# A change to a kernel

A Trainium2 kernel in raw Bass. Each change is traced through the code before it is run; then its result is given, and at the end why.

## The inputs

From the reference program:

~~~python
D_MODEL = 1024
BATCH = 1
SEQ = 512
DEPTH = 1
NSA_HEADS = 8
NSA_KV_GROUPS = 2
NSA_HEAD_DIM = 64
NSA_WIDTH = NSA_HEADS * NSA_HEAD_DIM
NSA_KV_WIDTH = NSA_KV_GROUPS * NSA_HEAD_DIM
CMP_LEN = 32
CMP_STRIDE = 16
CMP_HIDDEN = 256
SEL_BLOCK = 64
SEL_TOPN = 16
WINDOW = 512
Q_BLOCK = 128
ROPE_THETA = 500000.0
ROPE_DIM = NSA_HEAD_DIM // 4
RET_HEADS = 4
RET_QK_DIM = 128
RET_V_DIM = 256
RET_QK_WIDTH = RET_HEADS * RET_QK_DIM
RET_V_WIDTH = RET_HEADS * RET_V_DIM
RET_CHUNK = 128
RET_ROPE_BASE = 10000.0
RMS_EPS = 1e-6
GN_EPS = 1e-6
PROJ_SIZES = (
    NSA_WIDTH,
    NSA_KV_WIDTH,
    NSA_KV_WIDTH,
    NSA_KV_WIDTH,
    NSA_KV_WIDTH,
    NSA_KV_WIDTH,
    NSA_KV_WIDTH,
    NSA_HEADS * 3,
    NSA_WIDTH,
    RET_QK_WIDTH,
    RET_QK_WIDTH,
    RET_V_WIDTH,
    RET_V_WIDTH,
    D_MODEL,
    D_MODEL,
)
PROJ_TOTAL = sum(PROJ_SIZES)
D_MIX = 2 * D_MODEL
ATTN_WIDTH = D_MIX // 2
SB_HEAD_DIM = 64
SB_HEADS = ATTN_WIDTH // SB_HEAD_DIM
SB_BLOCK = 128
def setup_inputs(seed=0):
    out = dict(first_inputs(seed))
    for name, value in second_inputs(seed + 1).items():
        if name != "x":
            out[name + "_2"] = value
    return out
def setup_inputs(seed=0):
    import zlib
    import numpy as np
    out = dict(_drawn_inputs(seed))
    spreads = {}
    factors = {'b_nsa_gate': 7.661,
     'cmp_pe_k': 8.0,
     'cmp_pe_v': 8.0,
     'ffn1_pre_g_2': 5.284,
     'ffn1_post_g_2': 7.416,
     'mix_pre_g_2': 3.578,
     'conv_b_2': 4.508,
     'd_skip_2': 24.848,
     'ssd_norm_g_2': 6.818,
     'attn_norm_g_2': 7.096,
     'mix_post_g_2': 4.838,
     'xa_pre_g_2': 5.901,
     'mem_g_2': 3.881,
     'xa_post_g_2': 23.727,
     'ffn2_pre_g_2': 105.152,
     'ffn2_post_g_2': 198.532}
    for name, (base, spread) in spreads.items():
        noise = np.random.default_rng([zlib.crc32(name.encode()), seed]).standard_normal(out[name].shape)
        drawn = base * np.exp(spread * noise) if base else spread * noise
        out[name] = __import__('jax').numpy.asarray(drawn.astype(out[name].dtype))
    for name, factor in factors.items():
        out[name] = (out[name] * factor).astype(out[name].dtype)
    return out
~~~

## The kernel

This version passes the check below. Parts that the changes do not touch are left out, as marked.

~~~python
import itertools
from contextlib import ExitStack
import numpy as np
import concourse.bass as bass
from concourse import mybir
F32 = mybir.dt.float32
F32R = mybir.dt.float32r
ACT = mybir.ActivationFunctionType
ALU = mybir.AluOpType
AX = mybir.AxisListType.X
P = 128
S = 512
SC = S // P
# ... lines 14 to 21 left out
NSA_HEADS, NSA_GROUPS, DH = 8, 2, 64
NSA_PAIRS = NSA_HEADS // 2
NSA_SCALE = DH ** -0.5
# ... lines 25 to 27 left out
SB_PAIRS = 8
SSD_HEADS, SSD_P, SSD_N = 16, 64, 128
# ... lines 30 to 33 left out
XA_HEADS, XA_DH = 4, 256
# ... lines 35 to 40 left out
PARAMS = [("g_pre", DK), ("g_post", DK), ("g_ffn1_pre", DK), ("g_ffn1_post", DK), ("g_mix_pre", DK),
          ("g_attn", DK), ("g_ssd", DK), ("g_mix_post", DK), ("g_xa_pre", DK), ("g_mem", DK),
          ("g_xa_post", DK), ("g_ffn2_pre", DK), ("g_ffn2_post", DK), ("conv_b", CONV_TILES),
          ("conv_w", CONV_K * CONV_TILES), ("d_skip", DK), ("gate_b", 24), ("dt_b", SSD_HEADS),
          ("a_log", SSD_HEADS), ("pe_k", 32), ("pe_v", 32)]
# ... lines 46 to 51 left out
CONSTS = [("ident", P), ("ones", P), ("ones_ret", P), ("nsa_rot", P), ("causal", P), ("sb_mask", P),
          ("upper_incl", P), ("later", P), ("cmp_mask", SC * 32), ("cmp_keep", SC * 32)]
# ... lines 54 to 102 left out
OUT2 = [("a", m) for m in range(5)] + [("s", m) for m in range(5)] + [(half, m) for m in range(5, DK) for half in "as"]
BRANCH = {"out1": 0, "ffn1_down": 1, "out2": 2, "xa_o": 3, "ffn2_down": 4}
assert SLOT0["xa_v"] % 2 == 0 and HI_RING % 2 == 0 and RAW_RING % 2 == 0
ROWS = {n: j for j, n in enumerate(("pre", "post0", "post0_late", "pre0", "post1", "post1_late", "pre1", "attn", "ssd0",
# ... lines 107 to 125 left out
def tokens(h):
    return slice(h * HALF, (h + 1) * HALF)
def chunks(h):
    return slice(0, SC) if h is None else slice(h * SC // 2, (h + 1) * SC // 2)
def square_at(name, m, h):
    return m if h != 1 else DK + m - (DK - TAIL[name])
def wait_apart(eng, sem, value, seen):
    eng.wait_ge(sem, value)
    eng.sem_inc(seen, 1)
class Chain:
    def __init__(self, eng, sem):
        self.eng, self.sem, self.k = eng, sem, 0
# ... lines 138 to 141 left out
def block_program(nc, xT, mem_t, w_all, params, consts, rope, decay, w_gate, w_dt, w1k, w1v, w2k, w2v, out_t):
    ctx = ExitStack()
    with ctx:
        sems = {}
        def sem(name):
            if name not in sems:
                sems[name] = ctx.enter_context(nc.semaphore(name))
            return sems[name]
# ... lines 150 to 167 left out
        def place(name, shape, off, dt=F32):
            size = int(np.prod(shape[1:])) * 4
            assert arena0 + off * 1024 + size <= arena_end, (name, off, size, (arena_end - arena0) / 1024)
            return nc.alloc_sbuf_tensor_at(name, shape, dt, offset=arena0 + int(off * 1024))
# ... lines 172 to 174 left out
        def const(name):
            return CO[:, CCOL[name][0]:CCOL[name][1]]
        ACC = [ctx.enter_context(nc.psum_tensor(f"acc{b}", [P, S], F32)) for b in range(2)]
        PS = [ctx.enter_context(nc.psum_tensor(f"bank{b}", [P, S], F32)) for b in range(6)]
# ... lines 179 to 194 left out
        W2 = {"k": place("cmp_w2_k", [P, 2, DH], 101), "v": place("cmp_w2_v", [P, 2, DH], 101.5)}
        KCT = place("cmp_keys", [P, 2, 32], 112)
        VCT = place("cmp_values", [P, 2, DH], 112.25)
# ... lines 198 to 229 left out
        MGL = place("merged_lo", [P, 8, S], 32, F32R)
        MGH = place("merged_hi", [P, 8, S], 74, F32R)
        AH = place("ffn_hi", [P, FK, S], 32, F32R)
        AL = place("ffn_lo", [P, FK, S], 76, F32R)
        QKV = place("sb_qkv", [P, SB_RING * 3, S], 32)
        OSB = place("sb_out", [P, 8, S], 80)
        BVT = place("sb_v_tokens", [P, SC, P], 123)
        ATQ = place("sb_out_square", [P, S], 125)
        SBT = place("sb_weights_t", [P, 5, S], 104)
        SBV = place("sb_suffixed", [P, 3, S], 96)
        OSH = [place("sb_hi_a", [P, 2, S], 123, F32R), place("sb_hi_b", [P, 3, S], 56, F32R),
               place("sb_hi_c", [P, 4, S], 32, F32R)]
        OSL = place("sb_lo", [P, 8, S], 80, F32R)
        XB = place("ssd_xbc", [P, 8, S], 56)
        ZS = place("ssd_z", [P, 8, S], 32)
        XT = place("ssd_x_late", [P, 4, S], 72)
        BTK = place("ssd_b_tokens", [P, 2, SC, P], 96)
        CBM = place("ssd_cb", [P, 2, SC, P], 100)
# ... lines 248 to 254 stand in the diff
        WDR = place("dt_w_raw", [P, DK, SSD_HEADS], 111.5)
        WDH = place("dt_w_hi", [P, DK, SSD_HEADS], 112, F32R)
        WDL = place("dt_w_lo", [P, DK, SSD_HEADS], 112.5, F32R)
        DTX = place("dt_in", [P, SC, SSD_HEADS], 113.5)
        DTL = place("dt_log", [P, SC, SSD_HEADS], 113.75)
        DT = place("dt", [P, SC, SSD_HEADS], 114)
        ADT = place("a_dt", [P, SC, SSD_HEADS], 114.25)
        DEND = place("decay_to_end", [P, SC, SSD_HEADS], 114.5)
        CDEC = place("chunk_decay", [P, SC, SSD_HEADS], 114.75)
        EAL = place("a_exp", [P, SSD_HEADS], 113)
        YSH = [place("ssd_hi_a", [P, 4, S], 64, F32R), place("ssd_hi_b", [P, 4, S], 72, F32R)]
        YSL = [place("ssd_lo_a", [P, 4, S], 16, F32R), place("ssd_lo_b", [P, 4, S], 24, F32R)]
        XQ = place("xa_q", [P, 8, S], 32)
        XKT = place("xa_k", [P, 8, MEM], 48)
        MR = place("mem_raw", [P, DK, MEM], 48)
        MH = place("mem_hi", [P, DK, MEM], 96, F32R)
        ML = place("mem_lo", [P, DK, MEM], 104, F32R)
        MSQ = place("mem_square_sum", [P, MEM], 112)
# ... lines 273 to 278 left out
        CNM = place("xa_neg_max", [P, SC], 114.25)
        CSU = place("xa_sums", [P, SC], 114.5)
        CSR = place("xa_sum_recip", [P, SC], 114.75)
        ident, ones, ones_ret = const("ident"), const("ones"), const("ones_ret")
# ... lines 283 to 290 left out
        s_rsum, s_rroot = sem("row_summed"), sem("row_rooted")
# ... lines 292 to 313 left out
        def hidden_keys(b):
            return const("sb_mask").unsqueeze(1).broadcast_to([P, 1 if b < 2 else 2, P])
        def row_exp(n):
            return EV[:, n % 2, :]
# ... lines 318 to 340 left out
        def _(sp):
# ... lines 342 to 359 left out
            load_x(5, 6, 7)
            sp.dma_start(CO[:], consts).then_inc(s_in, 16)
            load_stage("nsa_rope", 3, 4)
            sp.dma_start(ROPE_N[:], rope[:, 0:2, :]).then_inc(s_in, 16)
            sp.dma_start(WGR[:], w_gate).then_inc(s_in, 16)
            load_stage("nsa_rope", 4)
            sp.dma_start(ROPE_R[:], rope[:, 2:4, :]).then_inc(s_late["rope_ret"], 16)
            load_stage("nsa_plain")
            for t in ("k", "v"):
                sp.dma_start(W1[t][:], w1k if t == "k" else w1v).then_inc(s_late["cmp_w"], 16)
                sp.dma_start(W2[t][:], w2k if t == "k" else w2v).then_inc(s_late["cmp_w"], 16)
            for name in ("ret_in", "z_ret", "z_nsa", "merge", "out1", "ffn1_up",
                         "ffn1_down", "sb_qkv", "sb_mix", "ssd_z", "out2", "xa_q", "xa_k", "xa_v", "xa_o", "ffn2_up",
                         "ffn2_down"):
                load_stage(name)
            for h in range(2):
                for k in range(DK):
                    sp.wait_ge(s_x, (8 + h) * DK + k + 1)
                    sp.dma_start(out_t[:, k, tokens(h)], X[:, k, tokens(h)]).then_inc(s_out, 16)
# ... lines 379 to 385 stand in the diff
                pool.wait_ge(sem("ret_decayed"), h * SC)
                pool.dma_start(RDEC[:], decay[:, h, :]).then_inc(s_late["decay"], 16)
            def residual_squares(b):
                for h in range(2):
                    for k in range(DK):
                        n, cols = (2 * b + h) * DK + k, tokens(h)
                        wait_apart(pool, s_asq, n + 1, sem("pool_seen"))
                        if k == 0:
                            nc.gpsimd.tensor_copy(SSQ[:, cols], SQB[:, 0, cols]).then_inc(s_aadd, 1)
                        else:
                            pool.wait_ge(s_aadd, n)
                            nc.gpsimd.tensor_tensor(SSQ[:, cols], SSQ[:, cols], SQB[:, k % 2, cols], ALU.add).then_inc(
                                s_aadd, 1)
            residual_squares(0)
            residual_squares(1)
            pool.dma_start(WDR[:], w_dt).then_inc(s_late["dt_w"], 16)
            def keep_later(view, op, blocks):
                return nc.gpsimd.affine_select(out=view, in_=view, compare_op=op, fill=0.0, base=0,
                                               pattern=[[0, blocks], [1, P]], channel_multiplier=-1)
            def attn_square(p):
                wait_apart(pool, sem("attn_squared"), p + 1, sem("pool_seen"))
                if p == 0:
                    nc.gpsimd.tensor_copy(SSQ[:], ATQ[:]).then_inc(sem("attn_added"), 1)
                else:
                    pool.wait_ge(sem("attn_added"), p)
# ... lines 411 to 423 stand in the diff
                    if n:
                        pool.wait_ge(s_rsum, ROWS["ssd0"] + 1)
                    nc.gpsimd.tensor_copy(SSQ[:], SQ[:, n % 2, :]).then_inc(s_yadd, 1)
# ... lines 427 to 442 stand in the diff
            pool.dma_start(MR[:], mem_t).then_inc(s_late["mem"], 16)
            for k in range(DK):
                wait_apart(pool, s_msq, k + 1, sem("pool_seen"))
                if k == 0:
                    nc.gpsimd.tensor_copy(MSQ[:], SQ[:, 0, 0:MEM]).then_inc(s_madd, 1)
                else:
                    pool.wait_ge(s_madd, k)
                    nc.gpsimd.tensor_tensor(MSQ[:], MSQ[:], SQ[:, k % 2, 0:MEM], ALU.add).then_inc(s_madd, 1)
            residual_squares(2)
            residual_squares(3)
        @block.scalar
        def _(act):
            A = nc.scalar.activation
            nc.scalar.sem_inc(sem("sb_out"), 1)
            def split_hi(c):
                nb = WIDTH[c]
                act.wait_ge(s_raw[c % RAW_RING], 16 * (c // RAW_RING + 1))
                if c >= HI_RING:
                    act.wait_ge(s_used, c - HI_RING + 1)
                A(WH[:, c % HI_RING, 0:nb * P], WR[:, c % RAW_RING, 0:nb * P], ACT.Copy).then_inc(s_hi, 1)
# ... lines 463 to 478 left out
            def product_hi(j, dst, n=S):
                act.wait_ge(s_pr, j + 1)
                A(dst, PR[:, j % 2, 0:n], ACT.Copy).then_inc(s_ph, 1)
# ... lines 482 to 484 left out
            def row_root(name, bank=5, dim=D, at=chunks(None)):
                act.wait_ge(s_rsum, ROWS[name] + 1)
                A(RQ[:, at], PS[bank][:, at], ACT.Sqrt, scale=1.0 / dim, bias=EPS).then_inc(s_rroot, 1)
            def squared(name, m, h=None):
                cols = slice(0, S) if h is None else tokens(h)
# ... lines 490 to 493 left out
            def gained(name, gain, m, h=None):
                cols = slice(0, S) if h is None else tokens(h)
                bank = acc_bank(name, m) if h is None else tail_bank(name, m, h)
                ins = A(FO[:, m, cols], bank[:, cols], ACT.Copy, scale=par(gain, m))
# ... lines 498 to 525 left out
            def boundary(b, name, gain, next_gain, following):
                slots = tail_slots(name)
                row_root(f"post{b}", at=chunks(0))
                for h in range(2):
                    for k in range(DK):
                        n, cols = (2 * b + h) * DK + k, tokens(h)
                        act.wait_ge(s_x, n + 1)
                        A(HH[:, k, cols], X[:, k, cols], ACT.Copy, scale=par(next_gain, k)).then_inc(s_bh, 1)
# ... lines 534 to 551 left out
                act.wait_ge(s_spread, ROWS[f"pre{b}"] + 1)
                A(RP[:], PS[3][:], ACT.Copy).then_inc(s_rp, 1)
            def plain(name, dst, n=S):
                stage(name, lambda t: A(dst[:, t, :], acc(name, t)[:, 0:n], ACT.Copy).then_inc(s_acc, 1))
            def start_hi(*ks):
                for k in ks:
                    act.wait_ge(s_xin[k], 16 if k else 32)
                    A(HH[:, k, :], X[:, k, :], ACT.Copy, scale=par("g_pre", k)).then_inc(s_bh, 1)
# ... lines 560 to 575 left out
            A(WGH[:], WGR[:], ACT.Copy).then_inc(sem("gate_w_hi"), 1)
            row_root("pre")
            def nsa_rope_tile(t):
# ... lines 579 to 581 left out
                A(ev("nsa_rope", t), acc("nsa_rope", t), ACT.Copy).then_inc(s_acc, 1)
# ... lines 583 to 586 left out
            act.wait_ge(s_spread, ROWS["pre"] + 1)
            A(RP[:], PS[4][:], ACT.Copy).then_inc(s_rp, 1)
# ... lines 589 to 595 left out
            A(IDR[:], ident, ACT.Copy)
            A(CAR[:], const("causal"), ACT.Copy)
            A(CMR[:], const("cmp_mask"), ACT.Copy).then_inc(sem("nsa_masks"), 1)
# ... lines 599 to 602 left out
            def ret_in_leaves(p, s):
# ... lines 604 to 609 left out
                A(dst, ACC[(TILE0["ret_in"] + s) % 2][:], ACT.Copy).then_inc(s_acc, 1)
            for p in range(NSA_PAIRS):
                for i in range(SC):
                    u, kw = p * SC + i, (i + 1) * P
                    act.wait_ge(sem("nsa_sel_max"), u + 1)
                    for hh in range(2):
                        A(PB[:, hh, 0:kw], PS[hh][:, 0:kw], ACT.Exp, bias=NM[:, 2 + hh:3 + hh], scale=NSA_SCALE,
                          accum_out=SU[:, 2 + hh:3 + hh])
                    act.wait_ge(sem("nsa_win_max"), u + 1)
                    for hh in range(2):
                        A(PB[:, 2 + hh, 0:kw], PS[2 + hh][:, 0:kw], ACT.Exp, bias=NM[:, 4 + hh:5 + hh], scale=NSA_SCALE,
                          accum_out=SU[:, 4 + hh:5 + hh])
                    for hh in range(2):
                        ins = A(PC[:, hh, 0:N_CMP], PS[4][:, 32 * hh:32 * hh + N_CMP], ACT.Exp, bias=NM[:, hh:hh + 1],
                                scale=NSA_SCALE)
                    ins.then_inc(sem("nsa_exp"), 1)
                    act.wait_ge(sem("nsa_sel_turned"), u + 1)
                    for hh in range(2):
                        ins = A(PTS[:, hh, 0:i + 1, :], PS[hh][:, 0:kw].rearrange("p (c t) -> p c t", t=P), ACT.Copy)
# ... lines 629 to 631 left out
                    elif p:
                        act.wait_ge(sem("nsa_pv"), p * SC)
                        A(OA[:, p - 1, :], PS[5][:], ACT.Copy).then_inc(sem("nsa_out"), 1)
# ... lines 635 to 637 left out
            A(OA[:, NSA_PAIRS - 1, :], PS[5][:], ACT.Copy).then_inc(sem("nsa_out"), 1)
            ret_in_leaves(NSA_PAIRS - 1, 3)
            act.wait_ge(sem("ret_roped"), 2 + 8)
            for h in range(RET_HEADS):
# ... lines 642 to 644 left out
                for e in range(2):
                    A(ORT[:, h * 2 + e, :], PS[3 + e][:], ACT.Copy).then_inc(sem("ret_out"), 1)
                split_hi(SLOT0["z_ret"] + 2 * h + AHEAD)
                act.wait_ge(sem("ret_var"), h + 1)
                A(TA[:], PS[1][:], ACT.Sqrt, bias=EPS).then_inc(sem("ret_root"), 1)
# ... lines 650 to 659 left out
            def merge_tile(t):
# ... lines 661 to 663 left out
                else:
                    act.wait_ge(s_acc, TILE0["merge"] + t)
                    A(ev("merge", t), acc("merge", t), ACT.Copy).then_inc(s_acc, 1)
# ... lines 667 to 677 left out
                        A(ev(up, t), ev(up, t), ACT.Silu).then_inc(sem("gate_made"), 1)
                stage(up, tile, 2, s_acc)
                branch(f"ffn{n}_down", f"g_ffn{n}_post")
            ffn(1)
            boundary(1, "ffn1_down", "g_ffn1_post", "g_mix_pre", "sb_qkv")
            base = SLOT0["sb_qkv"]
            for s in range(COUNT["sb_qkv"]):
                if s >= 2:
                    split_hi(base + s + AHEAD)
                if s == 3:
                    act.wait_ge(s_late["dt_w"], 16)
                    A(WDH[:], WDR[:], ACT.Copy).then_inc(sem("dt_w_hi"), 1)
                    A(EAL[:], par("a_log", 0, SSD_HEADS), ACT.Exp).then_inc(sem("a_exp"), 1)
                if s == 9:
                    act.wait_ge(sem("dt_in"), 1)
                    A(DTL[:], DTX[:], ACT.Abs).then_inc(sem("dt_log"), 1)
                    act.wait_ge(sem("dt_log"), 1)
                    A(DTL[:], DTL[:], ACT.Exp, scale=-1.0).then_inc(sem("dt_log"), 1)
                    act.wait_ge(sem("dt_log"), 2)
# ... lines 697 to 702 stand in the diff
                A(sb_tmp(b), PS[b][:], ACT.Abs).then_inc(sem("sb_log"), 1)
            def sb_neg_exp(p, b):
                act.wait_ge(sem("sb_log"), sb_step(p, "abs", b))
                A(sb_tmp(b), sb_tmp(b), ACT.Exp, scale=-1.0).then_inc(sem("sb_log"), 1)
            def sb_log(p, b):
                act.wait_ge(sem("sb_log"), sb_step(p, "exp", b))
                A(sb_tmp(b), sb_tmp(b), ACT.Ln, bias=1.0).then_inc(sem("sb_log"), 1)
            def sb_exp(p, b):
                if p == 0 and b == 0:
                    act.wait_ge(sem("sb_last_keys"), 1)
                act.wait_ge(sem("sb_scanned"), p * 5 + b + 1)
                A(sb_tmp(b), sb_suffixed(b), ACT.Exp, scale=-1.0).then_inc(sem("sb_exp"), 1)
            def sb_turned(p, b):
                act.wait_ge(sem("sb_turned"), p * 5 + b + 1)
                A(SBT[:, b, :], PS[b][:], ACT.Copy).then_inc(sem("sb_early_t"), 1)
            def out_square(p):
                if p:
                    act.wait_ge(sem("attn_added"), p)
                act.wait_ge(sem("sb_out"), p + 2)
# ... lines 722 to 729 left out
            def chain_to_log(p, slots):
                nonlocal nxt
                for what, b in SB_ORDER:
                    if (what, b) == ("log", 0) and p:
                        act.wait_ge(sem("sb_pv"), p)
                        A(OSB[:, p - 1, :], PS[5][:], ACT.Copy).then_inc(sem("sb_out"), 1)
# ... lines 736 to 744 left out
            for p in range(SB_PAIRS):
# ... lines 746 to 749 left out
                if p + 1 < SB_PAIRS:
# ... lines 751 to 755 left out
            act.wait_ge(sem("sb_pv"), SB_PAIRS)
            A(OSB[:, SB_PAIRS - 1, :], PS[5][:], ACT.Copy).then_inc(sem("sb_out"), 1)
            out_square(SB_PAIRS - 1)
            for t in range(4, CONV_TILES):
                conv_silu(t)
            for g in range(2):
                act.wait_ge(sem("ssd_bt"), g + 1)
                A(BTK[:, g], PS[3 + g][:].rearrange("p (c n) -> p c n", c=SC), ACT.Copy).then_inc(sem("ssd_b_tokens"), 1)
            def z_silu(t):
                act.wait_ge(s_acc, TILE0["ssd_z"] + t + 1)
                A(ZS[:, t, :], ZS[:, t, :], ACT.Silu).then_inc(sem("z_silu"), 1)
            z_silu(0)
            row_root("attn", 1)
            split_hi(nxt)
            nxt += 1
            act.wait_ge(s_spread, ROWS["attn"] + 1)
            A(ATTN_RS, PS[2][:], ACT.Copy).then_inc(sem("mixer_rstd"), 1)
            split_hi(nxt)
            nxt += 1
# ... lines 775 to 784 stand in the diff
                    act.wait_ge(s_yadd, n - 1)
                A(SQ[:, n % 2, :], ssd_x(n), ACT.Square).then_inc(s_ysq, 1)
# ... lines 787 to 792 stand in the diff
                    y_square(n - 1)
                if n == 5:
                    row_root("ssd0", 3, D // 2)
                if n == 6:
                    act.wait_ge(s_spread, ROWS["ssd0"] + 1)
                    A(SSD_RS, ACC[(TILE0["out2"] + 1) % 2][:], ACT.Copy).then_inc(sem("mixer_rstd"), 1)
                for name in MIXER.get(n, ()):
                    mixer_hi(name)
                split_hi(nxt)
                nxt += 1
                if n < 7:
                    decay_exps(n + 1)
                for u in {0: (1, 2), 2: (3, 4), 4: (5, 6), 5: (7,)}.get(n, ()):
                    z_silu(u)
            y_square(7)
            split_hi(nxt)
            row_root("ssd1", 1, D // 2)
            for name in MIXER[8]:
                mixer_hi(name)
# ... lines 812 to 831 left out
            for t in range(XA_K_TILES):
# ... lines 833 to 836 left out
                A(XKT[:, t, :], acc("xa_k", t)[:, 0:MEM], ACT.Copy).then_inc(s_acc, 1)
            def xa_exps(h):
                act.wait_ge(sem("xa_max"), h + 1)
                for i in range(SC):
                    A(CP[:, i, :], PS[1 + i // 2][:, (i % 2) * MEM:(i % 2 + 1) * MEM], ACT.Exp,
                      bias=CNM[:, i:i + 1], scale=XA_DH ** -0.5, accum_out=CSU[:, i:i + 1]).then_inc(sem("xa_exp"), 1)
            def xa_softmax(h):
# ... lines 844 to 847 left out
                A(CVT[:, h % 2], acc("xa_v", h)[:].rearrange("p (c f) -> p c f", c=2), ACT.Copy).then_inc(s_acc, 1)
                split_hi(c + 1 + AHEAD)
            def xa_head(h, more):
                for mc in range(2):
                    act.wait_ge(sem("xa_turned"), h * 2 + mc + 1)
                    A(CPT[:, mc, :], PS[3 + mc][:], ACT.Copy).then_inc(sem("xa_probs_t"), 1)
# ... lines 854 to 868 left out
        def _(dve):
# ... lines 870 to 872 left out
            V.sem_inc(s_fsq, EV_RING)
            V.sem_inc(sem("ret_roped"), 2)
            V.sem_inc(sem("conv_sum"), 2)
            V.sem_inc(sem("ssd_done"), 1)
# ... lines 877 to 911 left out
            def row_rstd(name, at=chunks(None)):
                dve.wait_ge(s_rroot, ROWS[name] + 1)
                V.reciprocal(RC[:, at], RQ[:, at]).then_inc(s_rcol, 1)
            def add_square(name, m, h=None):
                n, cols = SQUARES0[name] + square_at(name, m, h), slice(0, S) if h is None else tokens(h)
# ... lines 917 to 935 left out
            def boundary(b, name, factor, gain=None, following=None):
# ... lines 937 to 958 left out
                def late_spread():
                    dve.wait_ge(s_spread, ROWS[f"post{b}_late"] + 1)
                row_rstd(f"post{b}", chunks(0))
                dve.wait_ge(s_spread, ROWS[f"post{b}"] + 1)
# ... lines 963 to 1048 left out
            def blocks(t, src):
                for g in range(2):
                    kv = src[64 * g:64 * g + 64, :].rearrange("p (m b r) -> p m b r", b=8, r=2)
                    for r in range(2):
                        for a in range(2):
                            pe_at = PCOL["pe_" + t][0] + r * 16 + a * 8
                            last = TT(BLK[t][64 * r:64 * r + 64, 8 * a:8 * a + 8, g * N_CMP:(g + 1) * N_CMP],
                                      kv[:, a:a + N_CMP, :, r].rearrange("p m b -> p b m"),
                                      PA[64 * g:64 * g + 64, pe_at:pe_at + 8].unsqueeze(2).broadcast_to(
# ... lines 1058 to 1080 left out
            TT(GT[:], PS[2][:, 0:SC * 24].rearrange("p (c h) -> p c h", c=SC),
               par("gate_b", 0, 24).unsqueeze(1).broadcast_to([P, SC, 24]), ALU.add).then_inc(sem("gate_sum"), 1)
# ... lines 1083 to 1087 left out
            for g in range(2):
                V.tensor_copy(KCT[DH * g:DH * (g + 1), g, 0:N_CMP], PS[2][DH * g:DH * (g + 1), 0:N_CMP])
# ... lines 1090 to 1107 left out
            for p in range(NSA_PAIRS):
                for i in range(SC):
# ... lines 1110 to 1127 left out
                    keep = const("cmp_keep")[:, i * 32:i * 32 + N_CMP].unsqueeze(1).broadcast_to([P, 2, N_CMP])
# ... lines 1129 to 1139 left out
                    TT(pc, pc, SW[:, 0:2].unsqueeze(2).broadcast_to([P, 2, N_CMP]), ALU.mult).then_inc(
# ... lines 1141 to 1150 left out
            def centre_values(h):
# ... lines 1152 to 1156 left out
                for e in range(2):
                    STT(out=RVT[:, :, e * P:(e + 1) * P], in0=RMS[:].unsqueeze(2).broadcast_to([P, SC, P]),
# ... lines 1159 to 1235 left out
            def qkv_scaled(acc, kind, dst):
                if kind == "q":
                    ins = STT(out=dst, in0=acc, scalar=DH ** -0.5, in1=RP[:], op0=ALU.mult, op1=ALU.mult)
# ... lines 1239 to 1242 left out
            for s in range(COUNT["sb_qkv"]):
# ... lines 1244 to 1250 left out
                if s == 6:
                    dve.wait_ge(sem("dt_rows"), 1)
                    TT(NROWS[0:SSD_HEADS, :], PS[2][0:SSD_HEADS, :], RP[0:SSD_HEADS, :], ALU.mult).then_inc(
                        sem("dt_rows_copied"), 1)
                if s == 8:
                    dve.wait_ge(sem("dt_psum"), 1)
                    TT(DTX[:], PS[4][:, 0:SC * SSD_HEADS].rearrange("p (c h) -> p c h", c=SC),
                       par("dt_b", 0, SSD_HEADS).unsqueeze(1).broadcast_to([P, SC, SSD_HEADS]), ALU.add).then_inc(
                        sem("dt_in"), 1)
                if s == 10:
# ... lines 1261 to 1263 left out
                    STT(out=ADT[:], in0=DT[:], scalar=-1.0, in1=EAL[:].unsqueeze(1).broadcast_to([P, SC, SSD_HEADS]),
# ... lines 1265 to 1296 left out
            def sb_scan(p, b):
                dve.wait_ge(sem("sb_log_beta"), p * 5 + b + 1)
                for _, i, at in parts_of(b):
                    end, stop = at + (i + 1) * P - 1, at - 1 if at else None
                    below = slice(end - 1, stop, -1)
# ... lines 1302 to 1339 left out
            for p in range(SB_PAIRS):
# ... lines 1341 to 1363 left out
            def by_head(t, n, c0, c1, width):
                return t[:, c0:c1, 2 * n:2 * n + 2].unsqueeze(3).broadcast_to([P, c1 - c0, 2, width])
            def ssd_final(n):
# ... lines 1367 to 1369 left out
                dve.wait_ge(sem("ssd_row_exp"), n + 1)
                chain.link(TT(TB[:, P:S], row_exp(n)[:, P:S], PS[4][:, P:S], ALU.mult))
# ... lines 1372 to 1387 left out
            for n in range(8):
# ... lines 1389 to 1391 left out
                chain.link(TT(X1[:], PS[0][:].rearrange("p (c h d) -> p c h d", c=SC, h=2), by_head(DT, n, 0, SC, SSD_P),
                              ALU.mult))
                TT(X2[:], X1[:], by_head(DEND, n, 0, SC, SSD_P), ALU.mult).then_inc(sem("ssd_x12"), 1)
                for hh in range(2):
                    dve.wait_ge(sem("ssd_seg_exp"), n * 2 + hh + 1)
                    TT(LM[:, hh], LM[:, hh], CBM[:, n // 4], ALU.mult).then_inc(sem("ssd_m"), 1)
                if n == 1:
                    dve.wait_ge(sem("mixer_rstd"), 1)
                if n == 5:
                    row_rstd("ssd0")
# ... lines 1402 to 1408 left out
                for c in (1, 2):
                    for hh in range(2):
                        cols, h = slice(DH * hh, DH * (hh + 1)), 2 * n + hh
                        ins = STT(out=STT_[:, c, cols], in0=STT_[:, c - 1, cols], scalar=CDEC[:, c, h:h + 1],
                                  in1=PS[4][:, c * P + DH * hh:c * P + DH * (hh + 1)], op0=ALU.mult, op1=ALU.add)
# ... lines 1414 to 1426 left out
            dve.wait_ge(s_spread, ROWS["ssd1"] + 1)
# ... lines 1428 to 1430 left out
            def mem_steps(s):
                if s == 9:
                    row_rstd("mem", chunks(0))
                if s == 11:
                    dve.wait_ge(s_spread, ROWS["mem"] + 1)
# ... lines 1436 to 1445 left out
            def xa_softmax(h):
# ... lines 1447 to 1454 left out
                TT(CP[:], CP[:], CSR[:].unsqueeze(2).broadcast_to([P, SC, MEM]), ALU.mult).then_inc(sem("xa_scaled"), 1)
# ... lines 1456 to 1473 left out
        def _(pe):
            MM, TR = nc.tensor.matmul, nc.tensor.transpose
            def gemm(name, s, hi, lo, k0=0, n=S, made=None, half=None, ks=None, h=None):
# ... lines 1477 to 1481 left out
                tile, cols = TILE0[name] + t, slice(0, n) if h is None else tokens(h)
                bank = acc_bank(name, t) if h is None or name not in BRANCH else tail_bank(name, t, h)
                if half is not None:
                    ks = range(half * nb // 2, (half + 1) * nb // 2)
# ... lines 1486 to 1497 left out
                for k in ks:
# ... lines 1499 to 1502 left out
                    for r, (w, at, a) in enumerate(parts):
                        x = sb_hi(k)[:, cols] if a is OSH else a[:, k0 + k, cols]
                        ins = MM(bank[:, cols], w[:, at, k * P:(k + 1) * P], x,
# ... lines 1506 to 1513 left out
            def row_sums(name, bank=5, at=chunks(None), parts=(SSQ[:],)):
                for c in range(at.start, at.stop):
                    for j, part in enumerate(parts):
                        ins = MM(PS[bank][:, c:c + 1], part[:, c * P:(c + 1) * P], ones[:, 0:1], start=j == 0,
                                 stop=j == len(parts) - 1)
                ins.then_inc(s_rsum, 1)
            def row_spread(name, bank, at=chunks(None)):
                pe.wait_ge(s_rcol, ROWS[name] + 1)
                for c in range(at.start, at.stop):
                    ins = MM(bank[:, c * P:(c + 1) * P], RC[:, c:c + 1].broadcast_to([P, P]), ident, start=True, stop=True)
# ... lines 1524 to 1527 left out
            def tail(b, name, slot):
# ... lines 1529 to 1531 left out
                slot(slots[0], h=1, half=0)
                post_sums(b, name, 0)
                slot(slots[0], h=1, half=1)
# ... lines 1535 to 1537 left out
            def after_boundary(b, branch, name, between=None):
# ... lines 1539 to 1554 left out
                gemm(name, TOGETHER, HH, HL, half=0, h=1)
                row_spread(f"pre{b}", PS[3])
                gemm(name, TOGETHER, HH, HL, half=1, h=1)
# ... lines 1558 to 1563 left out
            def narrow_rows(bank, w_hi, w_lo, cols):
                for k in range(DK):
                    for r, (w, a) in enumerate(((w_hi, HH), (w_hi, HL), (w_lo, HH))):
                        ins = MM(PS[bank][0:cols, :], w[:, k, :], a[:, k, :], start=r == 0 and k == 0,
# ... lines 1568 to 1585 left out
            gemm("nsa_rope", TOGETHER, HH, HL, half=0)
            row_spread("pre", PS[4])
            gemm("nsa_rope", TOGETHER, HH, HL, half=1)
            def half_turn(t):
# ... lines 1590 to 1592 left out
                MM(PS[2 + t % 2][:], const("nsa_rot"), EV[:, (EV0["nsa_rope"] + t) % EV_RING, :], start=True,
# ... lines 1594 to 1611 left out
            for n, t in enumerate(("k", "v")):
# ... lines 1613 to 1616 left out
                for j in range(2):
                    for b in range(16):
                        ins = MM(PS[n][:, j * 2 * N_CMP:(j + 1) * 2 * N_CMP], W1[t][:, b, j * P:(j + 1) * P],
# ... lines 1620 to 1623 left out
            for g in range(2):
                for j in range(2):
                    MM(PS[2][DH * g:DH * (g + 1), 0:N_CMP], W2["k"][:, j, :], HG["k"][:, j, g * N_CMP:(g + 1) * N_CMP],
                       start=j == 0, stop=j == 1)
            for g in range(2):
                for j in range(2):
                    ins = MM(PS[2][0:N_CMP, P + DH * g:P + DH * (g + 1)], HG["v"][:, j, g * N_CMP:(g + 1) * N_CMP],
# ... lines 1631 to 1636 left out
            head_rows = (slice(0, DH), slice(DH, 2 * DH))
            def wide_scores(p, i, branch):
                kw = (i + 1) * P
                for hh, rows in enumerate(head_rows):
                    MM(PS[2 * branch + hh][:, 0:kw], QK[rows, p, i * P:(i + 1) * P], QK[rows, 5 + branch, 0:kw], start=True,
                       stop=False)
                for hh in range(2):
                    ins = MM(PS[2 * branch + hh][:, i * P:kw], IDR[:], CAR[:], start=False, stop=True)
                return ins
            def cmp_scores(p, i):
                MM(PS[4][:, 0:64], IDR[:], CMR[:, i * 32:(i + 1) * 32].unsqueeze(1).broadcast_to([P, 2, 32]), start=True,
                   stop=False)
                return MM(PS[4][:, 0:64], QK[:, p, i * P:(i + 1) * P], KCT[:].rearrange("p g c -> p (g c)"), start=False,
# ... lines 1650 to 1658 left out
            for p in range(NSA_PAIRS):
                for i in range(SC):
                    u, cols = p * SC + i, slice(i * P, (i + 1) * P)
# ... lines 1662 to 1679 left out
                    for c in range(i + 1):
                        for hh, rows in enumerate(head_rows):
                            MM(PS[5][rows, cols], VS[:, c, rows], PTS[:, hh, c, :], start=c == 0, stop=False)
                    for c in range(i + 1):
                        for hh, rows in enumerate(head_rows):
                            MM(PS[5][rows, cols], VW[:, c, rows], PTW[:, hh, c, :], start=False, stop=False)
                    for hh, rows in enumerate(head_rows):
                        ins = MM(PS[5][rows, cols], VCT[0:N_CMP, hh, :], PTC[0:N_CMP, hh, :], start=False, stop=True)
# ... lines 1688 to 1695 left out
            for h in range(RET_HEADS):
                if h:
                    pe.wait_ge(sem("ret_root"), h)
                for j in range(SC):
                    if j == 2:
                        pe.wait_ge(sem("ret_v_tokens"), h * 2 + 2)
                    MM(ret_score_bank(j)[:, 0:S - j * P], RQK[:, h + RET_HEADS, j * P:(j + 1) * P], RQK[:, h, j * P:S], start=True,
# ... lines 1703 to 1705 left out
                for j in range(SC):
                    pe.wait_ge(sem("ret_decayed"), h * SC + j + 1)
                    for e in range(2):
                        ins = MM(PS[3 + e][:, j * P:S], RVT[:, j, e * P:(e + 1) * P], RSM[:, j, 0:S - j * P],
# ... lines 1710 to 1715 left out
                for e in range(2):
                    ins = MM(PS[1][:], ones_ret, EV[:, 2 + e, :], start=e == 0, stop=e == 1)
# ... lines 1718 to 1729 left out
                out1(s)
            tail(0, "out1", out1)
            def ffn(n, entered, left, branch):
                after_boundary(entered, branch, f"ffn{n}_up")
                down = f"ffn{n}_down"
                def slot(s, **how):
                    gemm(down, s, AH, AL, (s % 3) * SLOT_K, made=PROD0[f"ffn{n}"], **how)
                for s in range(tail_slots(down)[0]):
                    slot(s)
                tail(left, down, slot)
            ffn(1, 0, 1, "out1")
            def dt_steps(s):
                if s == 6:
                    pe.wait_ge(sem("dt_w_lo"), 1)
                    narrow_rows(2, WDH, WDL, SSD_HEADS).then_inc(sem("dt_rows"), 1)
                if s == 7:
                    pe.wait_ge(sem("dt_rows_copied"), 1)
                    token_major(4, SSD_HEADS).then_inc(sem("dt_psum"), 1)
# ... lines 1748 to 1753 stand in the diff
            def mixed(names):
                for name in names:
                    gemm("sb_mix", MIX_AT[name], HH, HL)
            def qkv_ready(p, kinds):
                if p >= SB_RING:
                    pe.wait_ge(s_acc, TILE0["sb_mix"] + max(MIX_AT[f"{kind}{p}"] for kind in kinds) + 1)
            def scored(b, parts, p):
                for hh, i, at in parts:
                    rows = slice(DH * hh, DH * (hh + 1))
                    ins = MM(PS[b][:, at:at + (i + 1) * P], qkv("q", p)[rows, i * P:(i + 1) * P], qkv("k", p)[rows, 0:(i + 1) * P],
                             start=at == 0, stop=True, skip_group_check=True)
                return ins
            def long_blocks(p):
                for b in range(2):
                    scored(b, parts_of(b), p).then_inc(sem("sb_scored"), 1)
            def middle_blocks(p):
                for j in range(2):
                    for b in (2, 3):
# ... lines 1772 to 1785 left out
            def values(i, banks):
                for j in range(i + 1):
                    for hh in range(2):
                        b, at = [(b, at) for b in banks for h, blk, at in parts_of(b) if (h, blk) == (hh, i)][0]
                        rows = slice(DH * hh, DH * (hh + 1))
                        ins = MM(PS[5][rows, i * P:(i + 1) * P], BVT[:, j, rows], SBT[:, b, at + j * P:at + (j + 1) * P],
# ... lines 1792 to 1798 left out
            pe.wait_ge(sem("dt_decays"), 1)
# ... lines 1800 to 1805 left out
            for p in range(SB_PAIRS):
                more = p + 1 < SB_PAIRS
# ... lines 1808 to 1823 left out
                values(1, (4,)).then_inc(sem("sb_pv"), 1)
                if more:
                    last_block(p + 1, False)
                    mixed(MIX_TURNS[p][0:2])
                    qkv_ready(p + 1, "v")
                    v_turn(p + 1)
                    mixed(MIX_TURNS[p][2:])
            gemm("ssd_z", 0, HH, HL)
            pe.wait_ge(sem("conv_silu"), 4)
            for g in range(2):
                turn(3 + g, XB[:, 2 * g, :], SC).then_inc(sem("ssd_bt"), 1)
            pe.wait_ge(sem("sb_out"), SB_PAIRS + 1)
            for g in range(2):
                for c in range(SC):
                    cols = slice(c * P, (c + 1) * P)
                    ins = MM(PS[(5, 0)[g]][:, cols], XB[:, 2 * g, cols], XB[:, 2 * g + 1, cols], start=True, stop=True)
                ins.then_inc(sem("ssd_cb_psum"), 1)
            pe.wait_ge(sem("attn_added"), SB_PAIRS)
            row_sums("attn", 1)
            gemm("ssd_z", 1, HH, HL, half=0)
            row_spread("attn", PS[2])
# ... lines 1845 to 1866 stand in the diff
            pe.wait_ge(sem("mixer_rstd"), 1)
            decay_sums(0)
            pe.wait_ge(sem("ssd_cb"), 2)
            turn_x(0)
            for n in range(8):
                g = n // 4
                if n < 6:
# ... lines 1874 to 1880 stand in the diff
                    pe.wait_ge(s_acc, TILE0["out2"])
                    row_spread("ssd0", ACC[(TILE0["out2"] + 1) % 2])
                    gemm("out2", 0, OSH, OSL, half=1)
                if n == 7:
                    pe.wait_ge(sem("mixer_rstd"), 2)
                    gemm("out2", 1, OSH, OSL)
                pe.wait_ge(sem("ssd_x12"), n + 1)
                pe.wait_ge(sem("ssd_done"), n + 1)
                for c in range(SC - 1):
                    ins = MM(PS[4][:, c * P:(c + 1) * P], BTK[:, g, c, :], X2[:, c].rearrange("p h d -> p (h d)"),
                             start=True, stop=True)
                ins.then_inc(sem("ssd_new"), 1)
                pe.wait_ge(sem("ssd_m"), n * 2 + 2)
                for c in range(SC):
                    for hh in range(2):
                        MM(PS[5][DH * hh:DH * (hh + 1), c * P:(c + 1) * P], X1[:, c, hh, :], LM[:, hh, c, :],
                           start=True, stop=True)
                pe.wait_ge(sem("ssd_states"), n + 1)
                for c in range(1, SC):
                    ins = MM(PS[4][:, c * P:(c + 1) * P], STT_[:, c - 1, :], XB[:, 2 * g + 1, c * P:(c + 1) * P],
# ... lines 1901 to 1905 left out
            pe.wait_ge(sem("ssd_row_exp"), 8)
# ... lines 1907 to 1914 left out
            def out2(s, half=None, **how):
                if OUT2[s][0] == "a":
                    gemm("out2", s, OSH, OSL, half=half, **how)
# ... lines 1918 to 1932 left out
            def xa_scores(h):
                pe.wait_ge(s_acc, TILE0["xa_k"] + 2 * h + 2)
                for i in range(SC):
                    for e in range(2):
                        ins = MM(PS[1 + i // 2][:, (i % 2) * MEM:(i % 2 + 1) * MEM], XQ[:, h * 2 + e, i * P:(i + 1) * P],
                                 XKT[:, h * 2 + e, :], start=e == 0, stop=e == 1)
                ins.then_inc(sem("xa_scored"), 1)
            def xa_values(h):
# ... lines 1941 to 1943 left out
                for mc in range(2):
                    out = acc_bank("xa_v", h)[:, mc * XA_DH:(mc + 1) * XA_DH].rearrange("p (e f) -> p e f", e=2)
                    for k in range(DK):
                        for r, (w, at, m) in enumerate(((WH, c % HI_RING, MH), (WL, c % RAW_RING, MH), (WH, c % HI_RING, ML))):
                            ins = MM(out, m[:, k, mc * P:(mc + 1) * P], w[:, at:at + 2, k * P:(k + 1) * P],
                                     start=r == 0 and k == 0, stop=r == 2 and k == DK - 1)
                ins.then_inc(s_used, 2)
            def xa_head(h, more):
# ... lines 1952 to 1964 left out
                for e in range(2):
                    for mc in range(2):
                        ins = MM(PS[(5, 0)[e]][:], CVT[:, h % 2, mc, e * P:(e + 1) * P], CPT[:, mc, :], start=mc == 0,
# ... lines 1968 to 1985 left out
def shape_constants():
    k, m = np.arange(P)[:, None], np.arange(P)[None, :]
    rot = np.zeros((P, P))
    for d in range(P):
        if d % DH < 8:
            rot[d + 8, d] = 1
        elif d % DH < 16:
# ... lines 1993 to 1995 left out
    parts = {"ident": np.eye(P), "ones": np.ones((P, P)), "ones_ret": np.full((P, P), 1.0 / RET_DV), "nsa_rot": rot,
             "causal": np.where(m > k, NEG, 0.0), "sb_mask": np.where(m >= k, SB_NEG, 0.0),
             "upper_incl": 1.0 * (k <= m), "later": 1.0 * (k > m),
# ... lines 1999 to 2004 left out
    for d in range(P):
        if d % DH < 16:
            ang = pos * inv[d % 8]
            rope[d, 0] = np.cos(ang)
            rope[d, 1] = np.sin(ang) * (-1 if d % DH < 8 else 1)
# ... lines 2010 to 2025 left out
def stream(w_in, w_nsa_o, w_ret_o, w_out, ffn, w_in2, w_out2, wq, wkv, wo, pairs):
# ... lines 2027 to 2046 left out
    out += [flat(halves[half][:, m]) for half, m in OUT2]
# ... lines 2048 to 2052 left out
def kernel(x, norm_pre, w_in, b_nsa_gate, cmp_pe_k, cmp_w1_k, cmp_w2_k, cmp_pe_v, cmp_w1_v, cmp_w2_v, w_nsa_o,
# ... lines 2054 to 2060 left out
    pairs = np.concatenate([np.arange(DH) + DH * h for p in range(NSA_PAIRS) for h in (p, p + NSA_PAIRS)])
    def spread(v):
        return np.broadcast_to(v.reshape(1, -1), (P, v.size))
    def positions(pe):
        v = pe.reshape(16, 2, DH).transpose(2, 1, 0).reshape(DH, 32)
        return np.concatenate([v, v], axis=0)
    def hidden(w1):
        return w1.reshape(16, 2, DH, CMP_HIDDEN).transpose(1, 2, 0, 3).reshape(P, 16, CMP_HIDDEN)
    conv_w = a["conv_w_2"][0]
    values = {
# ... lines 2071 to 2078 left out
        "d_skip": columns(np.repeat(a["d_skip_2"][0], SSD_P)), "gate_b": spread(a["b_nsa_gate"]),
# ... lines 2080 to 2084 left out
    data = {
# ... lines 2086 to 2092 left out
        "w_gate": narrow(a["w_in"][:, 1280:1304]), "w_dt": narrow(w2in[:, -SSD_HEADS:]),
        "w1k": hidden(a["cmp_w1_k"]), "w1v": hidden(a["cmp_w1_v"]),
        "w2k": a["cmp_w2_k"].reshape(2, P, DH).transpose(1, 0, 2),
        "w2v": a["cmp_w2_v"].reshape(2, P, DH).transpose(1, 0, 2),
# ... lines 2097 to 2108 left out
~~~

## The check

Each version is built for the chip and then run in the instruction-level simulator with its race detector on. The run must end, and the outputs must be finite and agree with the reference within bounds. A version can fail by a data race, a semaphore race, a deadlock, NaN or inf, wrong values, a read of memory that it has not written, or a refusal by the build. The simulator fills memory that was never written with NaN and refuses most reads of bytes that still belong to an earlier tile.

## Change 1, to the kernel above

~~~diff
--- before.py
+++ after.py
@@ -248,7 +248,7 @@
         NROWS = EV[:, 3, :]
         X1 = place("ssd_x_dt", [P, SC, 2, SSD_P], 48)
         X2 = place("ssd_x_decayed", [P, SC, 2, SSD_P], 50)
-        LSG = place("ssd_segments", [P, SC, 2, P], 52)
+        ACS = place("a_dt_sums", [P, SC, SSD_HEADS], 127)
         LM = place("ssd_decays", [P, 2, SC, P], 104)
         ATTN_RS, SSD_RS = EV[:, 2, :], EV[:, 3, :]
         STT_ = place("ssd_states", [P, 3, P], 110)
@@ -379,7 +379,6 @@
             sp.wait_ge(s_out, 32 * DK)
         @block.gpsimd
         def _(pool):
-            nc.gpsimd.sem_inc(sem("ssd_rows"), 1)
             pool.wait_ge(sem("nsa_out"), NSA_PAIRS)
             pool.dma_start(RDEC[:], decay[:, 0, :]).then_inc(s_late["decay"], 16)
             for h in range(1, RET_HEADS):
@@ -411,13 +410,6 @@
                     nc.gpsimd.tensor_tensor(SSQ[:], SSQ[:], ATQ[:], ALU.add).then_inc(sem("attn_added"), 1)
             for p in range(SB_PAIRS - 1):
                 attn_square(p)
-            def segments(n):
-                heads = slice(n * 2, n * 2 + 2)
-                wait_apart(pool, sem("ssd_rows"), n + 1, sem("pool_seen"))
-                for c in range(SC):
-                    nc.gpsimd.tensor_tensor(LSG[:, c], const("later").unsqueeze(1).broadcast_to([P, 2, P]),
-                                            ADT[:, c, heads].unsqueeze(2).broadcast_to([P, 2, P]), ALU.mult).then_inc(
-                        sem("ssd_lhs"), 1)
             def ssd_square(n):
                 wait_apart(pool, s_ysq, n + 1, sem("pool_seen"))
                 if n % 4 == 0:
@@ -427,16 +419,12 @@
                 else:
                     pool.wait_ge(s_yadd, n)
                     nc.gpsimd.tensor_tensor(SSQ[:], SSQ[:], SQ[:, n % 2, :], ALU.add).then_inc(s_yadd, 1)
-            pool.wait_ge(sem("sb_pv"), SB_PAIRS)
-            segments(0)
             attn_square(SB_PAIRS - 1)
             for g in range(2):
                 pool.wait_ge(sem("ssd_cb"), g + 1)
                 keep_later(CBM[:, g], ALU.is_ge, SC).then_inc(sem("ssd_cb_masked"), 1)
             pool.wait_ge(s_rsum, ROWS["attn"] + 1)
             for n in range(8):
-                if n < 7:
-                    segments(n + 1)
                 if n:
                     ssd_square(n - 1)
             pool.wait_ge(sem("ssd_y"), 8)
@@ -697,6 +685,7 @@
                     A(DTL[:], DTL[:], ACT.Ln, bias=1.0).then_inc(sem("dt_log"), 1)
             act.wait_ge(sem("dt_sums"), 1)
             A(DEND[:], PS[5][:, 0:64].rearrange("p (c h) -> p c h", c=SC), ACT.Exp)
+            A(ACS[:], PS[5][:, 128:192].rearrange("p (c h) -> p c h", c=SC), ACT.Copy)
             A(CDEC[:], PS[5][:, 64:128].rearrange("p (c h) -> p c h", c=SC), ACT.Exp).then_inc(sem("dt_decays"), 1)
             def sb_abs(p, b):
                 act.wait_ge(sem("sb_scored"), p * 5 + b + 1)
@@ -775,10 +764,18 @@
             def decay_exps(n):
                 act.wait_ge(sem("ssd_seg"), n + 1)
                 for hh in range(2):
-                    A(LM[:, hh], PS[1 + hh][:].rearrange("p (c t) -> p c t", c=SC), ACT.Exp).then_inc(sem("ssd_seg_exp"), 1)
-                act.wait_ge(sem("ssd_rows"), n + 2)
+                    for c in range(SC):
+                        ins = A(LM[:, hh, c, :], PS[1 + hh][:, c * P:(c + 1) * P], ACT.Relu, scale=-1.0,
+                                bias=ACS[:, c, 2 * n + hh:2 * n + hh + 1])
+                    ins.then_inc(sem("ssd_fall"), 1)
+                for hh in range(2):
+                    act.wait_ge(sem("ssd_fall"), 2 * n + hh + 1)
+                    A(LM[:, hh], LM[:, hh], ACT.Exp, scale=-1.0).then_inc(sem("ssd_seg_exp"), 1)
                 act.wait_ge(sem("ssd_done"), max(n, 1))
-                A(row_exp(n)[:, P:S], PS[3][:, P:S], ACT.Exp).then_inc(sem("ssd_row_exp"), 1)
+                for hh in range(2):
+                    half = slice(DH * hh, DH * (hh + 1))
+                    ins = A(row_exp(n)[half, P:S], PS[1 + hh][half, P:S], ACT.Exp)
+                ins.then_inc(sem("ssd_row_exp"), 1)
             def y_square(n):
                 act.wait_ge(sem("ssd_done"), n + 2)
                 if n >= 2:
@@ -787,6 +784,7 @@
             def mixer_hi(name):
                 k = int(name[1])
                 product_hi(PROD0["mixer"] + MIXER_AT[name], sb_hi(k) if name[0] == "a" else YSH[k // 4][:, k % 4, :])
+            act.wait_ge(sem("dt_decays"), 1)
             decay_exps(0)
             for n in range(8):
                 if n:
@@ -1748,6 +1746,7 @@
                 if s == 11:
                     pe.wait_ge(sem("adt"), 1)
                     MM(PS[5][:, 0:64], const("later"), ADT[:].rearrange("p c h -> p (c h)"), start=True, stop=True)
+                    MM(PS[5][:, 128:192], const("upper_incl"), ADT[:].rearrange("p c h -> p (c h)"), start=True, stop=True)
                     MM(PS[5][:, 64:128], ones, ADT[:].rearrange("p c h -> p (c h)"), start=True, stop=True).then_inc(
                         sem("dt_sums"), 1)
             after_boundary(1, "ffn1_down", "sb_qkv", dt_steps)
@@ -1845,22 +1844,14 @@
             gemm("ssd_z", 1, HH, HL, half=1)
             pe.wait_ge(sem("ssd_b_tokens"), 2)
             def decay_sums(n):
+                if n:
+                    pe.wait_ge(sem("ssd_row_exp"), n)
                 for hh in range(2):
                     for c in range(SC):
-                        if hh == 0:
-                            pe.wait_ge(sem("ssd_lhs"), n * SC + c + 1)
-                        ins = MM(PS[1 + hh][:, c * P:(c + 1) * P], LSG[:, c, hh, :], const("upper_incl"), start=True, stop=True)
+                        ins = MM(PS[1 + hh][:, c * P:(c + 1) * P],
+                                 ADT[:, c, 2 * n + hh:2 * n + hh + 1].broadcast_to([P, P]), const("upper_incl"),
+                                 start=True, stop=True)
                 ins.then_inc(sem("ssd_seg"), 1)
-                if n:
-                    pe.wait_ge(sem("ssd_row_exp"), n)
-                if n == 6:
-                    pe.wait_ge(s_rroot, ROWS["ssd0"] + 1)
-                for c in range(1, SC):
-                    for hh in range(2):
-                        h = 2 * n + hh
-                        ins = MM(PS[3][DH * hh:DH * (hh + 1), c * P:(c + 1) * P],
-                                 ADT[:, c, h:h + 1].broadcast_to([P, SSD_P]), const("upper_incl"), start=True, stop=True)
-                ins.then_inc(sem("ssd_rows"), 1)
             def turn_x(n):
                 pe.wait_ge(sem("conv_silu"), CONV_TILES)
                 turn(0, ssd_x(n), SC).then_inc(sem("ssd_x_turned"), 1)
@@ -1874,7 +1865,6 @@
                     gemm("ssd_z", n + 2, HH, HL)
                 if n == 5:
                     pe.wait_ge(s_yadd, 4)
-                    pe.wait_ge(sem("ssd_row_exp"), n + 1)
                     row_sums("ssd0", 3)
                 if n == 6:
                     gemm("out2", 0, OSH, OSL, half=0)
~~~

### Trace

1. Hunks in order.
- Placement: `LSG` (52 KiB) goes; `ACS` `[P, SC, 16]` fp32 appears at 127.
- Pool: the first `ssd_rows` increment, `segments`, the `sb_pv` wait and the `ssd_lhs` increments go.
- ScalarE after `dt_sums`: a Copy of PS[5] columns 128:192 into `ACS`.
- `decay_exps`: four Relu per `hh` from PS[1+hh] into `LM`, a new semaphore `ssd_fall`, Exp in place, and the row exponentials now read PS[1+hh] instead of PS[3].
- ScalarE: a new wait for `dt_decays` before `decay_exps(0)`.
- PE `dt_steps`: a third matmul into PS[5] 128:192.
- PE `decay_sums`: stationary is broadcast `ADT`; the `ssd_row_exp` wait moves to the top; the PS[3] matmuls and the `s_rroot` wait go.
- PE at n == 5: the `ssd_row_exp` wait before `row_sums("ssd0", 3)` goes.

2. Is the arithmetic the same? Before, `LSG` was later[k,m]·adt[k], so the product with `upper_incl` gave the sum of adt over m < k ≤ t. Now bank 1+hh holds cum[t] on every partition m, since all 128 stationary columns are the same. `ACS` = `upper_incl` transposed times ADT, that is sum over k ≤ p of adt[k] = cum[p]. Relu(-cum[t] + cum[m]) is followed by Exp with scale -1. `ADT` is made with scalar -1.0 from `DT` and `EAL`, an exponential, so cum falls with t. For t ≥ m the argument is non-negative and the result is exp(cum[t]-cum[m]), as before. For t < m Relu gives 0 and Exp gives 1; the old empty sum also gave 1. `keep_later` zeroes that triangle of `CBM`. Nothing can overflow, as every exponent is ≤ 0. Rounding from subtracting two fp32 sums is small beside any plausible bound.

3. Indices: ADT flattens as c·16 + h, and the Copy views 64 columns as `(c h)` with c = 4, so h = 16. `ACS[:, c, 2n+hh]` for n = 0, 3, 7 takes heads 0/1, 6/7, 14/15, matching `ADT[:, c, 2n+hh]`. The old row matmul put head hh on partitions 64·hh onward; the new Exp reads PS[1+hh] on the same half into the same half of `row_exp(n)`, columns 128:512. Values agree.

4. Legality. ScalarE's bias may be a per-partition [P,1] operand, PSUM reads are allowed, and partition start 64 is a quadrant boundary. The stationary broadcast is a zero step in the free dimension, a form the old rows already used at width 64. Output is 128 fp32 columns in one bank.

5. PS[5] at s == 11: three matmuls, each start=True, on disjoint columns 0:64, 128:192, 64:128. The Trainium skill says a first-matmul flag clears has-written bits over the bank but not the data; none of the three accumulates, so the data survive. The increment sits on the last, and matmuls complete in program order. ScalarE waits `dt_sums` 1 before its three reads. PE's next printed guard is `pe.wait_ge(sem("dt_decays"), 1)`, whose increment is on the `CDEC` activation, after the `ACS` Copy in ScalarE's strict FIFO.

6. `ACS` space: 4·16·4 = 256 bytes, 127 to 127.25 KiB. `BVT` covers 123–125, `ATQ` 125–127, `sb_hi_a` 4 KiB from 123 to 127. None reaches 127. Placements in the left-out lines and the value of `arena_end` are not printed. Among printed names nothing overlaps.

7. Is `ACS` written before its reads? All 128 partitions and 64 columns are written by the Copy; the first Relu follows `act.wait_ge(sem("dt_decays"), 1)` on the same engine. This same-engine read needs a wait or an explicit drain rather than program order, and this wait supplies the order.

8. `ssd_fall`: n = 0 waits 1 then 2; n = 3 waits 7, 8; n = 7 waits 15, 16. Two increments per n, both from ScalarE, one on the fourth Relu of each hh. The first three Relu are ahead of it in a strict FIFO, so value 2n+hh+1 covers all of `LM[:, hh]`. The in-place Exp then increments `ssd_seg_exp` twice per n, as VectorE's `n * 2 + hh + 1` expects.

9. `LM` reuse: does the Relu of n+1 overwrite data PE still reads? The gate is `ssd_seg` n+2, raised by `decay_sums(n+1)`. Its call site in the loop is left out. The old Exp wrote the same bytes behind the same gate, on the same final segment matmul, so the earliest write is not moved ahead of its gate; in fact PE now reaches that matmul after an additional wait.

10. Banks 1 and 2: the row exponentials now read them later than the Relu. `decay_sums(n)` begins with `pe.wait_ge(sem("ssd_row_exp"), n)`. For n = 1 value 1 means `decay_exps(0)` ended both row reads; n = 7 needs 7. The increment is on the second half's Exp, last in FIFO. For n = 0, `mixer_rstd` 1 follows ScalarE's reads of PS[1] in `row_root("attn", 1)` and of PS[2]. After the loop, `pe.wait_ge(sem("ssd_row_exp"), 8)` stands before bank 1 serves "ssd1". No overlap is left open.

11. Could the early wait make a cycle? PE's `decay_sums(n+1)` needs `decay_exps(n)`, which needs `ssd_seg` n+1 (already issued), and `ssd_done` ≥ max(n,1). VectorE seeds `ssd_done` with 1, so that means final(n-2). PE had to see `ssd_done` n in iteration n-1 already. The old routine also waited for `ssd_row_exp` n before it finished; only its place moved. At n = 0, value 1 is the seed. No cycle arises.

12. PS[3]: the rows no longer go there. Earlier use is `turn(3+g)` read by ScalarE into `BTK`, closed by `pe.wait_ge(sem("ssd_b_tokens"), 2)`. At n = 5 `row_sums` writes columns 0:4; the removed `ssd_row_exp` wait guarded row reads that do not exist any more. The removed `s_rroot` wait at n = 6 kept `decay_sums(6)` off PS[3]; that writer is gone. The next printed PE user comes after `mixer_rstd` 2 at n = 7, raised by ScalarE behind `row_root("ssd0", 3, ...)`.

13. Pool's lost waits. `sb_pv` protected `LSG`, lying over `sb_qkv`; `attn_square(7)` has its own `attn_squared` 8 wait. `ssd_rows` gated only segments, and `ssd_lhs` only PE's use of them. `ssd_square` keeps `s_ysq`, `s_yadd` and, at n = 4, `s_rsum`. `SSQ` is still protected by the "attn" `s_rsum` wait. The `MR` DMA still waits `ssd_y` 8. Fewer `pool_seen` increments have no printed waiter.

14. `row_exp` buffer n % 2: the writes follow `ssd_done` ≥ n, final(n-2), unchanged. VectorE reads after `ssd_row_exp` n+1, now raised by the second half with the first ahead of it.

15. Weighing: no step followed to a failure. The riskiest access is the later row read of PS[1] and PS[2] against the next `decay_sums`, closed by the moved `pe.wait_ge(sem("ssd_row_exp"), n)`. The residue is the unprinted occupancy of 127 KiB and the unprinted call sites. The forecast is that the version passes.

Verdict before the run: it passes the check (chance of passing: 88 in 100).

### Result

The version passed the check.

## Why change 1 passed

A near version read memory that it had not written, or went out of bounds:

~~~text
RuntimeError: Attempt to read data for sbuf tensor a_dt_sums_125 (id: 93) accessed memory that's potentially conflicting with
  - sb_weights_t_112 (line 171, 
~~~

From that version to this one:

~~~diff
--- before.py
+++ after.py
@@ -249,5 +249,5 @@
         X1 = place("ssd_x_dt", [P, SC, 2, SSD_P], 48)
         X2 = place("ssd_x_decayed", [P, SC, 2, SSD_P], 50)
-        ACS = place("a_dt_sums", [P, SC, SSD_HEADS], 113.25)
+        ACS = place("a_dt_sums", [P, SC, SSD_HEADS], 127)
         LM = place("ssd_decays", [P, 2, SC, P], 104)
         ATTN_RS, SSD_RS = EV[:, 2, :], EV[:, 3, :]
~~~

The tightest point is the life of `ACS`. ScalarE fills it right after `dt_sums` and the first Relu of `decay_exps(0)` reads it only after all eight attention pairs; the last read is in `decay_exps(7)`. Its bytes must stay untouched throughout.

`ACS` is 4·16·4 = 256 bytes per partition, so `ACS = place("a_dt_sums", [P, SC, SSD_HEADS], 127)` spans 127 to 127.25 KiB. `SBT` is 5·512·4 = 10240 bytes at 104, ending at 114. `BVT`, `ATQ` and `sb_hi_a` all end at or below 127.

The near version put `ACS` at 113.25 to 113.5, inside `SBT`. There VectorE's `V.tensor_copy(SBT[:, b, :], PS[b][:])` with b = 4 covers 112 to 114 and replaces the sums before the Relu takes them as bias. The message names that pair: a read of `a_dt_sums` meeting bytes of `sb_weights_t`. Semaphores cannot cure this, since the write belongs between the fill and the read.

The deciding rule is the checker's, shown by the message: for most reads, bytes read through one tensor must not have been taken by another since. The offsets come from the code. With those bytes lost, the bias on a chip would be attention weights (not run).

The trace in hindsight. Step 6 decided it: it placed `ACS` at 127 to 127.25 KiB and found no printed neighbour there. It listed only the buffers just below 127 and did not mention `SBT`, whose long use makes the offsets near 113 unsafe. One clause of step 13 is false: `ssd_rows` did not gate only segments, since the diff also removes `act.wait_ge(sem("ssd_rows"), n + 2)` from `decay_exps`. That loss is harmless, because the row exponentials now read PS[1+hh], whose matmuls the `ssd_seg` wait already covers.

Step 6 left the other placements and `arena_end` open; step 9 rested on an unprinted call site; step 10 on unprinted lines after the loop; step 13's overlap with `sb_qkv` depends on `SB_RING`, which is not printed. The pass shows that none of these makes the version fail the simulator's checks.

To carry over. When a change adds a buffer at a fixed SBUF offset, list every buffer whose byte range covers that offset, and check which of them is written between the new buffer's fill and its last read.
